# A change to a kernel

A Trainium2 kernel in Tile. Each change is traced through the code before it is run; then its result is given, and at the end why.

## The inputs

From the reference program:

~~~python
D_MODEL = 1024
BATCH = 1
SEQ = 256
DEPTH = 2
A_PAIRS = ((128, 1), (512, 4), (2048, 16))
A_GROUPS = len(A_PAIRS)
A_HEADS = 4
A_HEAD_DIM = 128
A_GROUP_WIDTH = A_HEADS * A_HEAD_DIM
A_QKV_WIDTH = A_GROUPS * A_GROUP_WIDTH
A_OUT = A_GROUP_WIDTH
A_BLOCK = 128
ROPE_THETA = 500000.0
ROT_DIM = A_HEAD_DIM // 4
B_HEAD_DIM = 128
B_HEADS = D_MODEL // B_HEAD_DIM
B_WIDTH = B_HEADS * B_HEAD_DIM
CONV_K = 4
CHUNK = 64
IN_WIDTHS = (A_QKV_WIDTH, A_QKV_WIDTH, A_QKV_WIDTH,
             3 * B_WIDTH,
             B_WIDTH,
             B_HEADS,
             B_HEADS,
             D_MODEL, D_MODEL)
N_IN = int(sum(IN_WIDTHS))
IN_SPLITS = [int(s) for s in np.cumsum(IN_WIDTHS)[:-1]]
D_FF = 2816
N_EXPERTS = 8
TOP_K = 2
D_EXPERT = 3584
N_DENSE = (DEPTH + 1) // 2
N_MOE = DEPTH // 2
DN_ALPHA = (2 * DEPTH) ** 0.25
DN_BETA = (8 * DEPTH) ** -0.25
LN_EPS = 1e-5
RMS_EPS = 1e-6
kernel_name = "hybrid_dilated_attn_gated_deltanet_moe_deepnorm"
~~~

The reference program's inputs, by name, type and shape:

~~~text
x: float32 [1, 256, 1024]
positions: int32 [1, 256]
w_in: float32 [2, 1024, 10768]
conv_w: float32 [2, 4, 3072]
a_log: float32 [2, 8]
dt_bias: float32 [2, 8]
dn_norm_w: float32 [2, 128]
w_branch_a: float32 [2, 512, 1024]
w_branch_b: float32 [2, 1024, 1024]
w_out: float32 [2, 1024, 1024]
ln1_g: float32 [2, 1024]
ln1_b: float32 [2, 1024]
ffn_w_gate: float32 [1, 1024, 2816]
ffn_w_up: float32 [1, 1024, 2816]
ffn_w_down: float32 [1, 2816, 1024]
router_w: float32 [1, 1024, 8]
moe_w_gate: float32 [1, 8, 1024, 3584]
moe_w_up: float32 [1, 8, 1024, 3584]
moe_w_down: float32 [1, 8, 3584, 1024]
ln2_g: float32 [2, 1024]
ln2_b: float32 [2, 1024]
~~~

## The kernel

This version passes the check below. Parts that the changes do not touch are left out, as marked.

~~~python
import math
from contextlib import ExitStack
import numpy as np
import concourse.bass as bass
import concourse.tile as tile
from concourse import mybir
F32 = mybir.dt.float32
F32R = mybir.dt.float32r
BF16 = mybir.dt.bfloat16
I32 = mybir.dt.int32
U32 = mybir.dt.uint32
AF = mybir.ActivationFunctionType
OP = mybir.AluOpType
AX = mybir.AxisListType
PSUM = bass.MemoryType.PSUM
P = 128
D = 1024
S = 256
DEPTH = 2
ALPHA = (2 * DEPTH) ** 0.25
LN_EPS = 1e-5
RMS_EPS = 1e-6
D_FF = 2816
NE = 8
D_EXP = 3584
NEG = -1.0e30
C_QB, C_Z, C_BA, C_GA, C_GB = 4608, 7680, 8704, 8720, 9744
INV_FREQ = (500000.0 ** (-np.arange(0, 32, 2, dtype=np.float64) / 32)).astype(np.float32)
def f32(ap):
    return ap.bitcast(F32)
def hlf(tiles):
    def f(k, t):
        x = tiles[k // 2][:, k % 2]
        return x[:, t * P:(t + 1) * P], x[:, S + t * P:S + (t + 1) * P]
    return f
class Stream:
    def __init__(self, k, raw, spl):
        self.k, self.raw_cap, self.spl_cap = k, raw, spl
        self.subs = []
        self.key = {}
        self.raw = {}
        self.split = {}
        self.n_dma = 0
        self.n_split = 0
        self.retired = 0
        self.done_subs = set()
        self.share = False
        self.tail = 8
    def caps(self, raw, spl):
        self.raw_cap, self.spl_cap = raw, spl
    def add(self, key, src, kb, n):
        first = len(self.subs)
        for h in range(0, kb, 2):
            self.subs.append((src[:, h:h + 2], n))
        self.key[key] = list(range(first, len(self.subs)))
    def dma_to(self, i):
        while self.n_dma <= min(i, len(self.subs) - 1):
            src, n = self.subs[self.n_dma]
            t = self.k.k4([P, 2, 512], name="raw")
            self.k.nc.sync.dma_start(t[:, :, :n], src)
            self.raw[self.n_dma] = t
            self.n_dma += 1
    def advance(self, need=0):
        nc = self.k.nc
        top = min(max(self.retired + self.spl_cap - 1, need), len(self.subs) - 1)
        while self.n_split <= top:
            i = self.n_split
            n = self.subs[i][1]
            self.dma_to(i)
            raw = self.raw.pop(i)
            hi = self.k.k4([P, 2, 512], F32R, name="whi")
            lo = self.k.k4([P, 2, 512], F32R, name="wlo")
            self.k.last_act = nc.scalar.copy(hi[:, :, :n], raw[:, :, :n])
            share = self.share or 2 <= len(self.subs) - 1 - i < self.tail
            m = 1 if share else 2
            self.k.last_dve = nc.vector.tensor_tensor(lo[:, :m, :n], raw[:, :m, :n], f32(hi)[:, :m, :n], op=OP.subtract)
            if share:
                nc.gpsimd.tensor_tensor(lo[:, 1, :n], raw[:, 1, :n], f32(hi)[:, 1, :n], op=OP.subtract)
            self.split[i] = (hi, lo, 2, n)
            self.n_split += 1
            self.dma_to(self.n_split + self.raw_cap - 1)
        self.dma_to(self.n_split + self.raw_cap - 1)
    def use(self, s):
        self.advance(s)
        return self.split[s]
    def retire(self, s):
        self.done_subs.add(s)
        del self.split[s]
        while self.retired in self.done_subs:
            self.done_subs.discard(self.retired)
            self.retired += 1
class Kern:
    def __init__(self, tc, A, out, dbg=None, stop=None):
        self.tc, self.nc, self.A, self.out = tc, tc.nc, A, out
        self.dbg = dbg or {}
        self.stop = stop
        self.chains = []
        self.fronts = []
        self.flags = set()
        self.unit = 0
    def add_chain(self, gen, name, gap=2, front=False):
        c = [gen, name, -100, gap]
        if front:
            self.fronts.append(c)
        else:
            self.chains.append(c)
    def step_chain(self, c):
        try:
            r = next(c[0])
        except StopIteration:
            (self.fronts if c in self.fronts else self.chains).remove(c)
            self.flags.add(c[1])
            return True
        if r is not None:
            return False
        c[2] = self.unit
        return True
    def tick(self, n=3):
        self.unit += 1
        ran = 0
        for c in list(self.fronts):
            if self.step_chain(c):
                break
        for c in list(self.chains):
            if ran >= n:
                break
# ... lines 127 to 130 left out
    def finish(self, names):
        guard = 0
        while not all(n in self.flags for n in names):
            self.unit += 1
            for c in list(self.fronts) + list(self.chains):
                self.step_chain(c)
            guard += 1
            assert guard < 10000, (names, [c[1] for c in self.chains])
    def run(self, gen, n=3):
        for _ in gen:
            self.tick(n)
    def k4(self, shape, dt=F32, name="k4"):
        return self.sp.tile(shape, dt, name=name, tag="k4", bufs=self.n4)
    def k2(self, shape, dt=F32, name="k2"):
        return self.sp.tile(shape, dt, name=name, tag="k2", bufs=self.n2)
    def xa(self, shape, name):
        return self.mp.tile(shape, F32, name=name, tag="xa", bufs=2)
    def acc(self, name="acc"):
        return self.pp.tile([P, 512], F32, name=name, tag="acc", bufs=4)
    def bg(self, name="bg"):
        return self.pp.tile([P, 512], F32, name=name, tag="bg", bufs=4)
    def small(self, shape, name, bufs=1, dt=F32):
        return self.mp.tile(shape, dt, name=name, tag=name, bufs=bufs)
    def dump(self, key, ap):
        if key in self.dbg:
            self.nc.gpsimd.dma_start(self.dbg[key], ap)
    def transpose_hl(self, src_blocks, dst, k0, t):
        nc = self.nc
        n = len(src_blocks)
        ps = self.bg("tp")
        for j, b in enumerate(src_blocks):
            nc.tensor.transpose(ps[:, j * P:(j + 1) * P], b, self.ident)
        for j in range(0, n, 2):
            v = ps[:, j * P:(j + 2) * P].rearrange("p (k c) -> p k c", c=P)
            d = dst[(k0 + j) // 2]
            hi = d[:, :, t * P:(t + 1) * P]
            self.last_act = nc.scalar.copy(hi, v)
            self.last_dve = nc.vector.tensor_tensor(d[:, :, S + t * P:S + (t + 1) * P], v, f32(hi), op=OP.subtract)
    def hl(self, kb, name):
        return [self.k4([P, 2, 512], F32R, name=name) for _ in range(kb // 2)]
    def constants(self):
        nc, A = self.nc, self.A
        cp = self.cp
        jp = cp.tile([P, P], I32, name="jp")
        nc.gpsimd.iota(jp, pattern=[[1, P]], base=0, channel_multiplier=-1)
        self.ident = cp.tile([P, P], F32, name="ident")
        nc.vector.tensor_scalar(self.ident, jp[:, :P], 0.0, None, op0=OP.is_equal)
        self.ones = cp.tile([P, P], F32, name="ones")
        nc.vector.memset(self.ones, 1.0)
        self.jp = jp
    def constants2(self):
# ... lines 182 to 184 left out
        self.triU = cp.tile([P, P], F32, name="triU")
        nc.vector.tensor_scalar(self.triU, jp[:, :P], 0.0, None, op0=OP.is_ge)
        self.triS = cp.tile([P, P], BF16, name="triS")
        nc.vector.tensor_scalar(self.triS, jp[:, :P], 0.0, None, op0=OP.is_gt)
        self.ones16 = cp.tile([P, P], BF16, name="ones16")
        nc.vector.memset(self.ones16, 1.0)
        self.mbD = cp.tile([P, P], F32, name="mbD")
        nc.vector.tensor_scalar(self.mbD, jp[:, :P], 0.0, NEG, op0=OP.is_lt, op1=OP.mult)
        self.mhalf = cp.tile([P, 16], F32, name="mhalf")
        nc.vector.memset(self.mhalf, -0.5)
    def masks(self):
# ... lines 196 to 202 left out
        for g, dil in enumerate((1, 4, 16)):
            m = cp.tile([P, S], BF16, name=f"am{g}")
            nc.vector.tensor_scalar(ok[:, 0], di, 0.0, None, op0=OP.is_lt)
            if dil == 1:
                nc.vector.tensor_scalar(ok[:, 1], di, 128.0, None, op0=OP.is_gt)
            else:
                nc.vector.tensor_scalar(mi, di, dil - 1, None, op0=OP.bitwise_and)
                nc.vector.tensor_scalar(ok[:, 1], mi, 0.0, None, op0=OP.is_gt)
# ... lines 211 to 220 left out
        nc.vector.tensor_scalar(od, pi[:, 0], 1, None, op0=OP.bitwise_and)
        nc.vector.tensor_tensor(df[:, 0], pi[:, 0], pi[:, 1], op=OP.subtract)
        nc.vector.tensor_scalar(df[:, 0], df[:, 0], 1.0, None, op0=OP.is_equal)
        nc.vector.tensor_copy(df[:, 1], od)
        self.lmask = cp.tile([P, P], BF16, name="lm")
# ... lines 226 to 231 left out
    def rope_tables(self):
# ... lines 233 to 257 left out
        self.cos2 = self.cp.tile([P, 2, 2, 16], F32, name="cos2")
        self.sin2 = self.cp.tile([P, 2, 2, 16], F32, name="sin2")
# ... lines 260 to 262 left out
        nc.vector.tensor_copy(self.sin2[:, :, 1], cs[:, :, 1])
    def behind(self, *ins):
        es = ExitStack()
        for i in ins:
            es.enter_context(self.tc.issue_after(i.ins))
        return es
    def x_parts(self, t):
        for h in range(2):
            with self.behind(*([self.last_act, self.last_dve] if h or t else [])):
                self.transpose_hl([self.x[t][:, (h * 4 + k) * P:(h * 4 + k + 1) * P] for k in range(4)], self.xhl, h * 4, t)
    def x_late(self):
        for _ in range(2):
            yield
        with self.behind(self.last_pe):
            self.x_parts(1)
    def start_up(self):
        with self.behind(self.last_act, self.last_dve):
            self.prep_layer_small(self.L)
        yield
        with self.behind(self.last_act, self.last_dve):
            self.rope_tables()
        for _ in self.masks():
            yield
    def w_in(self, l, c0, n, kg):
        return self.A["w_in"][l, kg * 512:(kg + 1) * 512, c0:c0 + n].rearrange("(k p) n -> p k n", p=P)
    def plan(self):
        W, A = self.W, self.A
        def sq(w, r0, kb, c0, n):
            return w[r0 * P:(r0 + kb) * P, c0:c0 + n].rearrange("(k p) n -> p k n", p=P)
        for l in range(DEPTH):
            wi = A["w_in"][l]
            for kg in range(2):
                W.add(("at", l, 0, 0, kg), sq(wi, 4 * kg, 4, 0, 512), 4, 512)
            for half in range(2):
                for part in range(3):
                    for kg in range(2):
                        W.add(("qb", l, half, part, kg), sq(wi, 4 * kg, 4, C_QB + part * 1024 + half * 512, 512), 4, 512)
            for g in range(3):
                for part in range(1 if g == 0 else 0, 3):
                    for kg in range(2):
                        W.add(("at", l, g, part, kg), sq(wi, 4 * kg, 4, part * 1536 + g * 512, 512), 4, 512)
                for nm, c0 in ((("z", C_Z),), (), (("ga", C_GA), ("gb", C_GB)))[g]:
                    for f in range(2):
                        for kg in range(2):
                            W.add((nm, l, f, kg), sq(wi, 4 * kg, 4, c0 + f * 512, 512), 4, 512)
            for f in range(2):
                W.add(("ba", l, f, 0), sq(A["w_branch_a"][l], 0, 4, f * 512, 512), 4, 512)
                for kg in range(2):
                    W.add(("bb", l, f, kg), sq(A["w_branch_b"][l], 4 * kg, 4, f * 512, 512), 4, 512)
            for kg in range(2):
                for f in range(2):
                    W.add(("wo", l, f, kg), sq(A["w_out"][l], 4 * kg, 4, f * 512, 512), 4, 512)
            if l % 2 == 0:
                for c in range(6):
                    n = min(512, D_FF - c * 512)
                    for nm, w in (("fg", A["ffn_w_gate"][0]), ("fu", A["ffn_w_up"][0])):
                        for kg in range(2):
                            W.add((nm, c, kg), sq(w, 4 * kg, 4, c * 512, n), 4, n)
                for kg in range(6):
                    kb = min(4, 22 - kg * 4)
                    for f in range(2):
                        W.add(("fd", kg, f), sq(A["ffn_w_down"][0], 4 * kg, kb, f * 512, 512), kb, 512)
            else:
                prev = None
                for e in range(NE):
                    for c in range(7):
                        for nm, w in (("mg", A["moe_w_gate"][0, e]), ("mu", A["moe_w_up"][0, e])):
                            for kg in range(2):
                                W.add((nm, e, c, kg), sq(w, 4 * kg, 4, c * 512, 512), 4, 512)
                        if prev:
                            for f in range(2):
                                W.add(("md",) + prev + (f,), sq(A["moe_w_down"][0, prev[0]], 4 * prev[1], 4, f * 512, 512), 4, 512)
                        prev = (e, c)
                for f in range(2):
                    W.add(("md",) + prev + (f,), sq(A["moe_w_down"][0, prev[0]], 4 * prev[1], 4, f * 512, 512), 4, 512)
    def gemm(self, keys, accs, x, first=True, last=True, tiles=(0, 1)):
        nc, W = self.nc, self.W
        subs = [(s, k0) for key, k0 in keys for k0, s in zip(range(k0, 99, 2), W.key[key])]
        for i, (s, k0) in enumerate(subs):
            hi, lo, kb, n = W.use(s)
            for kk in range(kb):
                st = first and i == 0 and kk == 0
                en = last and i == len(subs) - 1 and kk == kb - 1
                for t in tiles:
                    xh, xl = x(k0 + kk, t)
                    o = accs[t][:, :n]
                    nc.tensor.matmul(o, lhsT=xh, rhs=hi[:, kk, :n], start=st, stop=False)
                    nc.tensor.matmul(o, lhsT=xh, rhs=lo[:, kk, :n], start=False, stop=False)
                    nc.tensor.matmul(o, lhsT=xl, rhs=hi[:, kk, :n], start=False, stop=en)
                if kk == kb - 1:
                    W.retire(s)
                yield
    def gemm_hold(self, groups, accs, x, first=True):
        nc, W = self.nc, self.W
        subs = [[(s, k) for key, k0 in g for k, s in zip(range(k0, 99, 2), W.key[key])] for g in groups]
        order = sorted((s, j, k) for j, g in enumerate(subs) for s, k in g)
        for t in range(2):
            for s, j, k0 in order:
                hi, lo, kb, n = W.use(s)
                for kk in range(kb):
                    st = first and (s, k0) == subs[j][0] and kk == 0
                    en = (s, k0) == subs[j][-1] and kk == kb - 1
                    xh, xl = x(k0 + kk, t)
                    o = accs[t][j][:, :n]
                    nc.tensor.matmul(o, lhsT=xh, rhs=hi[:, kk, :n], start=st, stop=False)
                    nc.tensor.matmul(o, lhsT=xh, rhs=lo[:, kk, :n], start=False, stop=False)
                    self.last_pe = nc.tensor.matmul(o, lhsT=xl, rhs=hi[:, kk, :n], start=False, stop=en)
                if t == 1:
                    W.retire(s)
                yield
            yield t
    def hold(self, groups, accs, x, done, first=True):
        for r in self.gemm_hold(groups, accs, x, first):
            if r is None:
                self.tick()
            else:
                done(r)
    def load_layer_small(self, l, q):
        nc, A = self.nc, self.A
        L = {}
# ... lines 383 to 387 left out
        def bc(v, n):
            return bass.AP(tensor=v.tensor, offset=v.offset, ap=[[0, P], [1, n]])
# ... lines 390 to 395 left out
    def prep_layer_small(self, L):
        nc = self.nc
        L["w16p"] = self.narrow_parts(L["w16"], 16)
        ps = self.bg("cwT")
        nc.tensor.transpose(ps[:, :96], L["cw"], self.ident[:96, :96])
        L["cwT"] = self.small([P, 96], "cwT", 1)
        nc.scalar.copy(L["cwT"], ps[:, :96])
        nc.scalar.activation(L["al"][:, 0], L["al"][:, 0], AF.Exp)
    def narrow(self, w, n, name, t):
# ... lines 405 to 410 left out
        fold = self.small([2 * n, n], "fold", 2)
        nc.scalar.copy(r, ps[:2 * n, :S])
        nc.vector.tensor_tensor(fold, self.ident[:2 * n, :n], self.ident[:2 * n, n:2 * n], op=OP.add)
        yield
# ... lines 415 to 420 left out
    def narrow_parts(self, w, n):
        nc = self.nc
        p = self.small([P, 8, 2 * n], f"wn{n}", 1, F32R)
        nc.scalar.copy(p[:, :, :n], w)
        nc.vector.tensor_tensor(p[:, :, n:], w, f32(p)[:, :, :n], op=OP.subtract)
        return p
    def beta_decay(self, L):
# ... lines 428 to 462 left out
        G = self.small([P, 2, 8], "G", 1)
        nc.vector.tensor_copy(G, ps[:, 0:16].rearrange("p (t h) -> p t h", t=2))
        ex = self.small([P, 2, 8], "eG", 1)
        et = self.small([P, 2, 8], "eT", 1)
        nc.vector.tensor_tensor(et, ps[:, 16:32].rearrange("p (t h) -> p t h", t=2), G, op=OP.subtract)
        nc.scalar.activation(et, et, AF.Exp)
        nc.scalar.activation(ex, G, AF.Exp, scale=1.0)
        nc.vector.tensor_scalar(ex, ex, -1.0, None, op0=OP.mult)
        L.update(beta=beta, G=G, neG=ex, eT=et)
    def qb_gemm(self, l, half, part, L):
        nc, W = self.nc, self.W
        a = [self.acc("qb0"), self.acc("qb1")]
        subs = [(s, 4 * kg + 2 * i) for kg in range(2) for i, s in enumerate(W.key["qb", l, half, part, kg])]
        for s, k0 in subs:
            hi, lo, kb, n = W.use(s)
            for kk in range(2):
                k = k0 + kk
                for b in range(4):
                    o = a[b // 2][:, (b % 2) * S:(b % 2 + 1) * S]
                    w = slice(b * P, (b + 1) * P)
                    nc.tensor.matmul(o, lhsT=hi[:, kk, w], rhs=self.xhl[k // 2][:, k % 2, :S],
                                     start=(k == 0 and b % 2 == 0), stop=False,
                                     skip_group_check=True)
                    nc.tensor.matmul(o, lhsT=hi[:, kk, w], rhs=self.xhl[k // 2][:, k % 2, S:], start=False, stop=False,
                                     skip_group_check=True)
                    nc.tensor.matmul(o, lhsT=lo[:, kk, w], rhs=self.xhl[k // 2][:, k % 2, :S], start=False, stop=(k == 7),
                                     skip_group_check=True)
                if kk == 1:
# ... lines 491 to 494 left out
        for j in range(2):
            nc.scalar.copy(cvs[:, 2 * j:2 * j + 2, 4:], a[j].rearrange("p (b i) -> p b i", b=2))
        for b in range(4):
            cv = cvs[:, b, 1:]
            self.add_chain(self.conv(L, half, part, b, cv), ("conv", l, half, part, b), 1, front=True)
        yield
    def conv(self, L, half, part, b, cv):
# ... lines 502 to 504 left out
        y = self.mp.tile([P, S], F32, name="cy", tag="cy", bufs=3)
        th = self.mp.tile([P, S], F32, name="cth", tag="cth", bufs=3)
# ... lines 507 to 511 left out
        if part == 2:
            dst = L["vT", half][:, b]
            nc.vector.scalar_tensor_tensor(dst, th, 1.0, y, op0=OP.add, op1=OP.mult)
        else:
            for c in range(2):
                nc.vector.scalar_tensor_tensor(L["kq", half, c][:, b, 1 - part], th[:, c * P:(c + 1) * P], 1.0,
                                               y[:, c * P:(c + 1) * P], op0=OP.add, op1=OP.mult)
    def wait(self, *names):
        while not all(n in self.flags for n in names):
            yield "wait"
    def stats(self, l, L, half):
        nc = self.nc
        yield from self.wait(*[("conv", l, half, p, b) for p in range(2) for b in range(4)], ("bd", l))
        H = [P, 4, P]
        ss = self.small([P, 2, 2, 4], "ss", 2)
        for c in range(2):
            for j in range(2):
# ... lines 529 to 531 left out
                if (c, j) == (0, 0):
                    kt = self.k2(H, name="kt")
                    nc.scalar.copy(kt, ps.rearrange("p (h i) -> p h i", h=4))
                    L["kt", half] = kt
                sq = self.k2(H, name="sq")
# ... lines 537 to 555 left out
    def pin(self, f, *a, **kw):
        return self.tc.keep_in_program_order(f(*a, **kw))
    def diagonal(self, l, L, half):
        nc = self.nc
        n = 16
        q = nc.sync
        def blocks(t, h):
            return bass.AP(tensor=t.tensor, offset=t.offset + h * P, ap=[[n * 4 * P + n, P // n], [4 * P, n], [1, n]])
# ... lines 564 to 574 left out
        for _ in range(self.Y0):
            yield
        for j in range(n - 1):
# ... lines 578 to 581 left out
            if j == 0:
                self.tc.keep_in_program_order(r)
            nc.vector.tensor_tensor(X[:, j + 1:, :j + 1], X[:, j + 1:, :j + 1], tmp[:, :m, :j + 1], op=OP.subtract)
            if j % self.YK == 0:
                yield
        for _ in range(self.Y1):
# ... lines 588 to 596 left out
        for _ in range(self.Y2):
            yield
    def delta(self, l, L, half, c):
# ... lines 600 to 605 left out
        H = [P, 4, P]
# ... lines 607 to 618 left out
        for h in range(4):
            nc.vector.scalar_tensor_tensor(dec[:, h], ps[:, h * P:(h + 1) * P],
                                           L["G"][:, c, half * 4 + h:half * 4 + h + 1], self.mbD,
                                           op0=OP.subtract, op1=OP.add)
        nc.scalar.activation(dec, dec, AF.Exp)
        if c == 1:
            nc.gpsimd.tensor_tensor(qE, qE, kq[:, :, 1], op=OP.mult)
        yield
        LT = self.k2(H, name="LT")
        AT = self.k2(H, name="AT")
        for hp in range(2):
# ... lines 630 to 640 left out
            yield
        self.pin(nc.sync.dma_start, self.lx[half, c], LT.rearrange("p h i -> p (h i)"))
        self.flags.add(("LT", l, half, c))
        yield from self.wait(("diag", l, half))
        Dm = L["Dm", half, c]
        E = self.k2(H, name="E")
# ... lines 647 to 775 left out
    def rope(self, x, L, l, g, part):
# ... lines 777 to 779 left out
        for t in range(2):
            xr = x[:, t].rearrange("p (h d) -> p h d", h=4)[:, :, :32].rearrange("p h (j i) -> p h j i", j=2)
            a = self.mp.tile(A4, F32, name="ra", tag="ra", bufs=2)
            b = self.mp.tile(A4, F32, name="rb", tag="rb", bufs=2)
# ... lines 784 to 798 left out
    def attention(self, l, L, g):
# ... lines 800 to 805 left out
        O = self.k4([P, 2, 512], name="O")
        nm = self.small([P, 4], "nm", 3)
        pr = []
        for t in range(2):
            K = P * (t + 1)
# ... lines 811 to 851 left out
    def combine(self, l, L):
        nc = self.nc
        M = self.small([P, 2, 4], "cM", 1)
# ... lines 855 to 869 left out
        H = [P, 4, P]
# ... lines 871 to 883 left out
    def nat(self, keys, x):
        a = [self.acc("n0"), self.acc("n1")]
        yield from self.gemm(keys, a, x)
        return a
# ... lines 888 to 901 left out
    def gate_gemm(self, l, nm, f, L):
        nc = self.nc
        a = yield from self.nat([((nm, l, f, kg), 4 * kg) for kg in range(2)], hlf(self.xhl))
        for t in range(2):
            if f == 0:
                L[nm, t] = self.k4([P, D], name=nm)
            nc.scalar.activation(L[nm, t][:, f * 512:(f + 1) * 512], a[t], AF.Tanh, scale=0.5)
        yield
# ... lines 910 to 926 left out
    def merge_t(self, L, f, t):
        yield "later"
        if t == 0:
            self.mT += self.hl(4, "mT")
        self.transpose_hl([L["ga", t][:, (f * 4 + k) * P:(f * 4 + k + 1) * P] for k in range(4)], self.mT, f * 4, t)
    def norm_stats(self, t, eps):
        nc = self.nc
        x = self.x[t]
        st = self.small([P, 2, 6], "bnst", 2)
        for h in range(2):
            nc.vector.bn_stats(st[:, h], x[:, h * 512:(h + 1) * 512])
        mv = self.small([P, 4], "bnmv", 2)
        nc.vector.bn_aggr(mv[:, 0:2], st)
        nc.vector.tensor_scalar(mv[:, 2:3], mv[:, 1:2], eps, None, op0=OP.add)
        nc.gpsimd.tensor_tensor(mv[:, 3:4], mv[:, 2:3], self.mhalf[:, 0:1], op=OP.pow)
        return mv
    def layer_norm(self, t, eps, g, b, dst):
        nc = self.nc
        x = self.x[t]
        mv = self.norm_stats(t, eps)
        for h in range(2):
            s = slice(h * 512, (h + 1) * 512)
            nc.vector.scalar_tensor_tensor(x[:, s], x[:, s], mv[:, 0:1], g[:, s], op0=OP.subtract, op1=OP.mult)
            nc.vector.scalar_tensor_tensor(x[:, s], x[:, s], mv[:, 3:4], b[:, s], op0=OP.mult, op1=OP.add)
            self.transpose_hl([x[:, (h * 4 + k) * P:(h * 4 + k + 1) * P] for k in range(4)], dst, h * 4, t)
    def ln_params(self, which, l, q):
        out = []
        for s in "gb":
            t = self.k4([P, D], name="ln" + s)
            v = self.A[f"ln{which}_{s}"][l]
            q.dma_start(t, bass.AP(tensor=v.tensor, offset=v.offset, ap=[[0, P], [1, D]]))
            out.append(t)
        return out
    def layer(self, l):
        nc = self.nc
        L = self.L
        if l:
            self.prep_layer_small(L)
        for half in range(2):
            for c in range(2):
                L["kq", half, c] = self.k4([P, 4, 2, P], name="kq")
        if l == 0:
            self.add_chain(self.x_late(), ("x",), 1)
        self.run(self.at_gemm(l, 0, 0, L))
        if l == 0:
            self.add_chain(self.start_up(), ("start",), 3)
        self.W.caps(*self.CAP_MID)
        self.add_chain(self.beta_decay(L), ("bd", l), 2)
        for half in range(2):
            L["vT", half] = self.k4([P, 4, S], name="vT")
            for part in range(3):
                self.W.share = True
                self.run(self.qb_gemm(l, half, part, L))
                self.W.share = False
            self.add_chain(self.stats(l, L, half), ("stats", l, half), 2)
            for c in range(2):
                self.add_chain(self.delta(l, L, half, c), ("delta", l, half, c), 2)
            self.add_chain(self.diagonal(l, L, half), ("diag", l, half), 2)
        for g in range(3):
            for part in range(1 if g == 0 else 0, 3):
                self.run(self.at_gemm(l, g, part, L))
            if g == 0:
# ... lines 989 to 1002 left out
        self.x = self.load_x(l)
        self.W.caps(*(self.CAP_WO1 if l else self.CAP_WO))
        wa = {t: [self.acc("wo"), self.acc("wo")] for t in range(2)}
        self.finish([("mrg", l, f, t) for f in range(2) for t in range(2)])
        def done(t):
            if l and t == 0:
                self.W.caps(*self.CAP_MOE0)
            for f in range(2):
                xs = self.x[t][:, f * 512:(f + 1) * 512]
                nc.vector.scalar_tensor_tensor(xs, xs, 2.0 * ALPHA, wa[t][f], op0=OP.mult, op1=OP.add)
            self.layer_norm(t, 4 * LN_EPS, g1, b1, self.xhl)
            self.dump(f"x1_{l}_{t}", self.x[t])
        self.W.share = bool(l)
        self.hold([[(("wo", l, f, kg), 4 * kg) for kg in range(2)] for f in range(2)], wa, hlf(self.mT), done)
    def ffn(self):
# ... lines 1018 to 1022 left out
        for c in range(6):
# ... lines 1024 to 1029 left out
            def up(t, au):
                nc.vector.tensor_tensor(gs[t][:, :n], gs[t][:, :n], au[:, :n], op=OP.mult)
                self.add_chain(self.ffn_t(gs[t], ht, t), ("ffn", c, t), 1, front=True)
            if c == 0:
                a = {t: [self.acc("fg"), self.acc("fu")] for t in range(2)}
                def done(t):
                    nc.scalar.activation(gs[t][:, :n], a[t][0][:, :n], AF.Silu)
                    up(t, a[t][1])
                self.hold(kg_, a, xk, done)
                self.W.caps(*self.CAP_FFN)
            else:
                ag = [self.acc("fg0"), self.acc("fg1")]
                self.run(self.gemm(kg_[0], ag, xk))
# ... lines 1043 to 1056 left out
        self.finish([("ffn", kg, t) for kg in (4, 5) for t in range(2)])
        self.W.caps(*self.CAP_FD)
        def done(t):
            for f in range(2):
                xs = self.x[t][:, f * 512:(f + 1) * 512]
                nc.vector.scalar_tensor_tensor(xs, xs, ALPHA, acc[t][f], op0=OP.mult, op1=OP.add)
            self.layer_norm(t, LN_EPS, g2, b2, self.xhl)
            nc.gpsimd.dma_start(self.xd[t * P:(t + 1) * P, :], self.x[t])
            self.dump(f"x2_0_{t}", self.x[t])
        self.hold([[(("fd", kg, f), 4 * kg) for kg in (4, 5)] for f in range(2)], acc, hk, done, first=False)
    def ffn_t(self, g, ht, t):
        nc = self.nc
        yield "later"
        n = 2 * len(ht)
        ps = self.bg("tp")
        for j in range(n):
            nc.tensor.transpose(ps[:, j * P:(j + 1) * P], g[:, j * P:(j + 1) * P], self.ident)
        for j in range(len(ht)):
            v = ps[:, j * S:(j + 1) * S].rearrange("p (k c) -> p k c", c=P)
            hi = ht[j][:, :, t * P:(t + 1) * P]
            nc.scalar.copy(hi, v)
            nc.vector.tensor_tensor(ht[j][:, :, S + t * P:S + (t + 1) * P], v, f32(hi), op=OP.subtract)
    def route(self):
        nc = self.nc
# ... lines 1081 to 1085 left out
        self.ioP = cp.tile([P, P], F32, name="ioP")
        nc.gpsimd.iota(self.ioP, pattern=[[1, P]], base=0, channel_multiplier=0, allow_small_or_imprecise_dtypes=True)
        with self.behind(self.last_act, self.last_dve):
            rp = self.narrow_parts(rw, 8)
        mx = self.small([P, 2, 8], "mx")
# ... lines 1091 to 1095 left out
        for t in range(2):
# ... lines 1097 to 1102 left out
            yield
            hi = self.k4([P, D], F32R, name="xnh")
            lo = self.k4([P, D], F32R, name="xnl")
            nc.scalar.copy(hi, self.x[t])
            nc.vector.tensor_tensor(lo, self.x[t], f32(hi), op=OP.subtract)
            self.xn[0].append(hi)
            self.xn[1].append(lo)
        ps = self.bg("rank")
        nc.tensor.matmul(ps[:, 0:8], lhsT=self.triS, rhs=sel[:, 0], start=True, stop=True)
# ... lines 1112 to 1120 left out
        pw = self.small([P, 2, 2], "pw")
        nc.vector.tensor_tensor(pw[:, :, 1], mx[:, :, 1], mx[:, :, 0], op=OP.subtract)
        nc.scalar.activation(pw[:, :, 1], pw[:, :, 1], AF.Exp)
        nc.vector.tensor_scalar(pw[:, :, 0], pw[:, :, 1], 1.0, None, op0=OP.add)
# ... lines 1125 to 1127 left out
        for t in range(2):
            nc.vector.tensor_tensor(gt[:, t], sel[:, t], first[:, t], op=OP.subtract)
            nc.vector.tensor_scalar(gt[:, t], gt[:, t], pw[:, t, 1:2], None, op0=OP.mult)
            nc.vector.scalar_tensor_tensor(gt[:, t], first[:, t], pw[:, t, 0:1], gt[:, t], op0=OP.mult, op1=OP.add)
# ... lines 1132 to 1141 left out
    def place(self, pr):
        nc = self.nc
        self.Pt[pr] = self.k2([P, 2, 2, P], F32R, name="Pt")
        for e in range(2):
            for t in range(2):
                nc.vector.tensor_scalar(self.Pt[pr][:, t, e], self.ioP, self.rk[:, t, 2 * pr + e:2 * pr + e + 1], None,
                                        op0=OP.is_equal)
    def gather(self, pr):
        nc = self.nc
        if pr not in self.Pt:
            self.place(pr)
        tiles = []
        for d in range(8):
            if d % 2 == 0:
                tiles.append(self.k4([P, 2, 512], F32R, name="xe"))
            ps = self.bg("xe")
            for j in range(2):
                for t in range(2):
                    nc.tensor.matmul(ps[:, j * S:(j + 1) * S], lhsT=self.xn[j][t][:, d * P:(d + 1) * P],
                                     rhs=self.Pt[pr][:, t].rearrange("p e c -> p (e c)"),
                                     start=(t == 0), stop=(t == 1))
            nc.scalar.copy(tiles[-1][:, d % 2], ps)
            if d == 7:
                self.xe[pr] = tiles
            yield
    def slots(self, e):
# ... lines 1168 to 1175 left out
        PT = self.mp.tile([P, S], F32R, name="PT", tag="PT", bufs=2)
        gs = self.small([P, 1], "gs", 2)
        nc.scalar.copy(PT, ps[:, :S])
        nc.vector.tensor_copy(gs, ps[:, S + e:S + e + 1])
        self.PT[e] = (PT, gs)
        yield
    def hidden_t(self, h, key):
        nc = self.nc
        yield "later"
        ps = self.bg("ht")
        for j in range(4):
            o, cs = ps[:, j * P:(j + 1) * P], slice(j * P, (j + 1) * P)
            if isinstance(h, list):
                for t in range(2):
                    nc.tensor.matmul(o, lhsT=h[t][:, cs], rhs=f32(self.Pt[0])[:, t, 0], start=(t == 0), stop=(t == 1))
            else:
                nc.tensor.transpose(o, h[:, cs], self.ident)
        ht = self.k4([P, 4, S], F32R, name="hte")
        v = ps.rearrange("p (k c) -> p k c", c=P)
        nc.scalar.copy(ht[:, :, :P], v)
        nc.vector.tensor_tensor(ht[:, :, P:], v, f32(ht)[:, :, :P], op=OP.subtract)
        self.ht[key] = ht
    def scatter(self, e, f, oe):
        nc = self.nc
        PT, gs = self.PT[e]
        hi = self.k2([P, 512], F32R, name="oh")
        lo = self.k2([P, 512], F32R, name="ol")
        nc.scalar.activation(hi, oe, AF.Copy, scale=gs)
        nc.vector.scalar_tensor_tensor(lo, oe, gs, f32(hi), op0=OP.mult, op1=OP.subtract)
        yield
        for t in range(2):
            ps = self.bg("sc")
            nc.tensor.matmul(ps, lhsT=PT[:, t * P:(t + 1) * P], rhs=hi, start=True, stop=False)
            nc.tensor.matmul(ps, lhsT=PT[:, t * P:(t + 1) * P], rhs=lo, start=False, stop=True)
            ys = self.x[t][:, f * 512:(f + 1) * 512]
            nc.vector.tensor_tensor(ys, ys, ps, op=OP.add)
            yield
    def down(self, e, c):
        if c == 0:
            self.oe = [self.bg("oe"), self.bg("oe")]
        self.finish([("ht", e, c)])
        ht = self.ht.pop((e, c))
        def xf(k, t):
            return ht[:, k - 4 * c, :P], ht[:, k - 4 * c, P:]
        for f in range(2):
            yield from self.gemm([(("md", e, c, f), 4 * c)], {0: self.oe[f]}, xf, first=(c == 0), last=(c == 6), tiles=(0,))
            if c == 6:
                self.add_chain(self.scatter(e, f, self.oe[f]), ("scat", e, f), 1)
    def expert(self, e, c, nm):
        a = self.acc(nm)
        xf = hlf(self.xe[e // 2])
        yield from self.gemm([((nm, e, c, kg), 4 * kg) for kg in range(2)], {e % 2: a}, xf, tiles=(e % 2,))
        return a
    def dense(self):
        nc = self.nc
        xk = hlf(self.xhl)
        keys = [[((nm, 0, 0, kg), 4 * kg) for kg in range(2)] for nm in ("mg", "mu")]
        g = [self.k2([P, 512], name="mgd") for _ in range(2)]
        a = {t: [self.acc("mg")] for t in range(2)}
        def done(t):
            nc.scalar.activation(g[t], a[t][0], AF.Tanh, scale=0.5)
            nc.vector.scalar_tensor_tensor(g[t], g[t], 1.0, a[t][0], op0=OP.add, op1=OP.mult)
        self.hold(keys[:1], a, xk, done)
        self.W.share = False
        self.W.caps(*self.CAP_MOE)
        b = [self.acc("mu") for _ in range(2)]
        self.run(self.gemm(keys[1], b, xk))
        for t in range(2):
            nc.vector.scalar_tensor_tensor(g[t], g[t], 0.5, b[t], op0=OP.mult, op1=OP.mult)
        self.finish([("route",)])
        self.add_chain(self.hidden_t(g, (0, 0)), ("ht", 0, 0), 1, front=True)
    def moe(self):
        nc = self.nc
        self.Pt, self.xe, self.PT, self.ht = {}, {}, {}, {}
        self.add_chain(self.route(), ("route",), 1)
        self.dense()
        prev = (0, 0)
        for e in range(NE):
            self.add_chain(self.slots(e), ("slots", e), 1)
            for c in range(0 if e else 1, 7):
                if e % 2 == 1 and c == 4 and e < NE - 1:
                    self.add_chain(self.gather(e // 2 + 1), ("gather", e // 2 + 1), 1)
                if c == 0 and e % 2 == 0:
                    self.finish([("gather", e // 2)])
                res = {}
                def go(nm):
                    res[nm] = yield from self.expert(e, c, nm)
                self.run(go("mg"))
                g = self.k2([P, 512], name="mgs")
                nc.scalar.activation(g, res["mg"], AF.Silu)
                if (e, c) == (NE - 1, 5):
                    self.W.caps(*self.CAP_END)
                self.run(go("mu"))
                nc.vector.tensor_tensor(g, g, res["mu"], op=OP.mult)
                self.add_chain(self.hidden_t(g, (e, c)), ("ht", e, c), 1, front=True)
                self.run(self.down(*prev))
                prev = (e, c)
        self.run(self.down(*prev))
        self.finish([("scat", e, f) for e in range(NE) for f in range(2)])
        self.overflow()
        g2, b2 = self.ln_params(2, 1, nc.sync)
        self.last_norm(g2, b2)
    def last_norm(self, g, b):
        nc = self.nc
        mv = [self.norm_stats(t, LN_EPS) for t in range(2)]
        for t in range(2):
            x = self.x[t]
            nb = self.small([P, 1], "nb", 2)
            nc.vector.scalar_tensor_tensor(nb, mv[t][:, 0:1], -1.0, mv[t][:, 3:4], op0=OP.mult, op1=OP.mult)
            for h in range(2):
                s = slice(h * 512, (h + 1) * 512)
                nc.scalar.activation(x[:, s], x[:, s], AF.Identity, bias=nb, scale=mv[t][:, 3:4])
                nc.vector.tensor_tensor(x[:, s], x[:, s], g[:, s], op=OP.mult)
                (nc.vector if h else nc.gpsimd).tensor_tensor(x[:, s], x[:, s], b[:, s], op=OP.add)
                nc.sync.dma_start(self.out[0, t * P:(t + 1) * P, s], x[:, s])
    def overflow(self):
        tc, nc, A = self.tc, self.nc, self.A
        n = nc.values_load(self.cnti[0:1, 0:1], min_val=0, max_val=S)
        rk = self.small([P, 2, 8], "rk2")
        gt = self.small([P, 2, 8], "gt2")
        tm = self.small([P, 2, 2, 8], "rt2")
        nc.vector.tensor_scalar(rk, self.rk, -float(P), None, op0=OP.add)
        nc.vector.tensor_copy(gt, self.gt)
        with tc.If(n > P):
            with tc.For_i(0, NE, 1) as e:
                def w(nm, r0, c0):
                    return A[nm][0, bass.ds(e, 1), r0:r0 + 256, c0:c0 + 512].rearrange("o (k p) n -> p (o k) n", p=P)
                def load(nm, r0, c0):
                    ts = [self.k4([P, 2, 512], name="raw") for _ in range(2)]
                    for j, t in enumerate(ts):
                        nc.sync.dma_start(t, w(nm, r0 + 256 * j, c0))
                    return ts
                p2 = self.k4([P, 2, P], name="p2")
                for t in range(2):
                    nc.vector.tensor_scalar(p2[:, t], self.ioP, rk[:, t, 0:1], None, op0=OP.is_equal)
# ... lines 1311 to 1313 left out
                for t in range(2):
                    nc.tensor.matmul(ps[:, S:S + 1], lhsT=p2[:, t], rhs=gt[:, t, 0:1], start=(t == 0), stop=(t == 1))
                pt = self.k4([P, S + 1], name="pt2")
                nc.vector.tensor_copy(pt, ps[:, :S + 1])
                xe = self.k4([P, 8, P], name="xe2")
                for d in range(8):
                    ps = self.bg("xe")
                    for j in range(2):
                        for t in range(2):
                            nc.tensor.matmul(ps[:, :P], lhsT=f32(self.xn[j][t])[:, d * P:(d + 1) * P], rhs=p2[:, t],
                                             start=(j == 0 and t == 0), stop=(j == 1 and t == 1))
                    nc.vector.tensor_copy(xe[:, d], ps[:, :P])
                oe = [self.bg("oe"), self.bg("oe")]
                for c in range(7):
# ... lines 1328 to 1337 left out
                    nc.vector.tensor_tensor(g, g, a["moe_w_up"], op=OP.mult)
                    ps = self.bg("ht")
                    for j in range(4):
                        nc.tensor.transpose(ps[:, j * P:(j + 1) * P], g[:, j * P:(j + 1) * P], self.ident)
                    ht = self.k2([P, 4, P], name="ht2")
                    nc.scalar.copy(ht, ps.rearrange("p (k c) -> p k c", c=P))
                    for f in range(2):
                        wt = load("moe_w_down", c * 512, f * 512)
                        for kk in range(4):
                            nc.tensor.matmul(oe[f], lhsT=ht[:, kk], rhs=wt[kk // 2][:, kk % 2], start=(c == 0 and kk == 0),
                                             stop=(c == 6 and kk == 3))
                for f in range(2):
                    o = self.k2([P, 512], name="o2")
                    nc.vector.tensor_scalar(o, oe[f], pt[:, S:S + 1], None, op0=OP.mult)
                    for t in range(2):
                        ps = self.bg("sc")
                        nc.tensor.matmul(ps, lhsT=pt[:, t * P:(t + 1) * P], rhs=o, start=True, stop=True)
                        ys = self.x[t][:, f * 512:(f + 1) * 512]
                        nc.vector.tensor_tensor(ys, ys, ps, op=OP.add)
                for j, v in enumerate((rk, gt)):
                    nc.vector.tensor_copy(tm[:, j], v)
                    nc.vector.tensor_copy(v[:, :, 0:7], tm[:, j, :, 1:8])
    def load_x(self, l):
        x = [self.xa([P, D], f"x{t}") for t in range(2)]
        for t in range(2):
            src = self.A["x"][0] if l == 0 else self.xd
            self.nc.gpsimd.dma_start(x[t], src[t * P:(t + 1) * P, :])
        return x
    def build(self):
        tc, nc, A = self.tc, self.nc, self.A
        self.n4, self.n2 = 36, 16
        self.Y0, self.YK, self.Y1, self.Y2 = 2, 3, 3, 3
        self.CAP_MID = (6, 4)
        self.CAP_WO = (6, 9)
        self.CAP_FFN = (8, 5)
        self.CAP_FD = (6, 7)
        self.CAP_WO1 = (6, 10)
        self.CAP_MOE0 = (12, 5)
        self.CAP_MOE = (12, 5)
        self.CAP_END = (12, 5)
        with ExitStack() as es:
            self.cp = es.enter_context(tc.tile_pool(name="consts", bufs=1))
            self.mp = es.enter_context(tc.tile_pool(name="misc", bufs=1))
            self.pp = es.enter_context(tc.tile_pool(name="psum", bufs=1, space=PSUM))
            xd = es.enter_context(tc.tile_pool(name="xd", bufs=1, space=bass.MemoryType.DRAM))
            self.xd = xd.tile([S, D], F32, name="xd")
            hc = [(h, c) for h in range(2) for c in range(2)]
            self.lx = {k: xd.tile([P, 4 * P], F32, name=f"lx{k[0]}{k[1]}") for k in hc}
            self.dx = {k: xd.tile([P, 4 * P], F32, name=f"dx{k[0]}{k[1]}") for k in hc}
            self.sp = es.enter_context(tc.tile_pool(name="slots", bufs=1))
            self.W = Stream(self, 6, 6)
            self.plan()
            self.x = [self.xa([P, D], f"x{t}") for t in range(2)]
            for h in range(2):
                nc.sync.dma_start(self.x[0][:, h * 512:(h + 1) * 512], A["x"][0, :P, h * 512:(h + 1) * 512])
            self.W.dma_to(1)
            nc.sync.dma_start(self.x[1], A["x"][0, P:, :])
            self.W.dma_to(3)
            self.L = self.load_layer_small(0, nc.sync)
            self.pos = self.small([P, 2], "pos", 1, I32)
            with nc.allow_non_contiguous_dma(reason="positions"):
                nc.sync.dma_start(self.pos, A["positions"][0].rearrange("(t p) -> p t", p=P))
            self.xhl = self.hl(8, "xhl")
            self.bT = [None, None]
            self.constants()
            self.x_parts(0)
            self.constants2()
            self.W.advance()
            self.layer(0)
            if self.stop == "l0":
                return self.end()
            self.ffn()
            if self.stop == "f0":
                return self.end()
            self.layer(1)
            if self.stop == "l1":
                return self.end()
            self.moe()
    def end(self):
        for t in range(2):
            self.nc.gpsimd.dma_start(self.out[0, t * P:(t + 1) * P, :], self.x[t])
_INS = ["x", "positions", "w_in", "conv_w", "a_log", "dt_bias", "dn_norm_w", "w_branch_a", "w_branch_b", "w_out",
        "ln1_g", "ln1_b", "ffn_w_gate", "ffn_w_up", "ffn_w_down", "router_w", "moe_w_gate", "moe_w_up",
        "moe_w_down", "ln2_g", "ln2_b"]
def kernel(**inputs):
# ... lines 1423 to 1426 left out
    for name in _INS:
        a = np.ascontiguousarray(inputs[name])
        arrays["in_" + name] = a
        aps[name] = nc.dram_tensor("in_" + name, a.shape, mybir.dt.from_np(a.dtype), kind="ExternalInput").ap()
    out = nc.dram_tensor("out_x", (1, S, D), F32, kind="ExternalOutput").ap()
# ... lines 1432 to 1436 left out
~~~

## The check

Each version is built for the chip and then run in the instruction-level simulator with its race detector on. The run must end, and the outputs must be finite and agree with the reference within bounds. A version can fail by a data race, a semaphore race, a deadlock, NaN or inf, wrong values, a read of memory that it has not written, or a refusal by the build. The simulator fills memory that was never written with NaN and refuses most reads of bytes that still belong to an earlier tile. Tile gives a tile its slot at its first write; tiles of one tag take their slots in the order in which the code first writes them, while other ready work may be reordered; a deadlock over slots is found when the kernel is built. The race detector takes semaphore waits and drains, with what follows from them, as order. Queue order serves between TensorE's matmuls and transposes, except in the row-tile case below; on another engine it does not order a compute instruction's write after an earlier compute instruction's read, whatever the distance. It also counts as data races, when nothing orders them, two engines on one PSUM bank and 32-partition quadrant, reads included; two matmuls from different row tiles of one tiling mode into one bank and quadrant; and two Pool instructions in which different Q7 cores both read or both write the same 16 partitions, the cores being counted from each operand's start partition. A wait on an engine's compute instruction covers its earlier compute instructions. Most reads of SBUF or PSUM bytes last written under another tensor's name are refused, padding included.

## Change 1, to the kernel above

~~~diff
--- before.py
+++ after.py
@@ -45,7 +45,8 @@
         self.retired = 0
         self.done_subs = set()
         self.share = False
-        self.tail = 8
+        self.moe = 0
+        self.SHARE, self.HALVES = 3, 3
     def caps(self, raw, spl):
         self.raw_cap, self.spl_cap = raw, spl
     def add(self, key, src, kb, n):
@@ -56,26 +57,39 @@
     def dma_to(self, i):
         while self.n_dma <= min(i, len(self.subs) - 1):
             src, n = self.subs[self.n_dma]
-            t = self.k.k4([P, 2, 512], name="raw")
-            self.k.nc.sync.dma_start(t[:, :, :n], src)
+            q = self.k.nc.sync
+            if self.n_dma >= self.moe and self.n_dma % self.HALVES == 0:
+                t = [self.k.k2([P, 512], name="rawh") for _ in range(2)]
+                for k in range(2):
+                    q.dma_start(t[k][:, :n], src[:, k])
+            else:
+                t = self.k.k4([P, 2, 512], name="raw")
+                q.dma_start(t[:, :, :n], src)
             self.raw[self.n_dma] = t
             self.n_dma += 1
     def advance(self, need=0):
-        nc = self.k.nc
+        k, nc = self.k, self.k.nc
         top = min(max(self.retired + self.spl_cap - 1, need), len(self.subs) - 1)
         while self.n_split <= top:
             i = self.n_split
             n = self.subs[i][1]
             self.dma_to(i)
             raw = self.raw.pop(i)
-            hi = self.k.k4([P, 2, 512], F32R, name="whi")
-            lo = self.k.k4([P, 2, 512], F32R, name="wlo")
-            self.k.last_act = nc.scalar.copy(hi[:, :, :n], raw[:, :, :n])
-            share = self.share or 2 <= len(self.subs) - 1 - i < self.tail
-            m = 1 if share else 2
-            self.k.last_dve = nc.vector.tensor_tensor(lo[:, :m, :n], raw[:, :m, :n], f32(hi)[:, :m, :n], op=OP.subtract)
-            if share:
-                nc.gpsimd.tensor_tensor(lo[:, 1, :n], raw[:, 1, :n], f32(hi)[:, 1, :n], op=OP.subtract)
+            hi = k.k4([P, 2, 512], F32R, name="whi")
+            lo = k.k4([P, 2, 512], F32R, name="wlo")
+            share = self.share or (i >= self.moe and i % self.SHARE == 0)
+            if isinstance(raw, list):
+                parts = [(raw[j][:, None], j, j + 1) for j in range(2)]
+                for r, a, b in parts:
+                    k.last_act = nc.scalar.copy(hi[:, a:b, :n], r[:, :, :n])
+            else:
+                k.last_act = nc.scalar.copy(hi[:, :, :n], raw[:, :, :n])
+                parts = [(raw[:, j:j + 1], j, j + 1) for j in range(2)] if share else [(raw, 0, 2)]
+            for r, a, b in parts:
+                ins = (nc.gpsimd if share and a else nc.vector).tensor_tensor(lo[:, a:b, :n], r[:, :, :n],
+                                                                              f32(hi)[:, a:b, :n], op=OP.subtract)
+                if not (share and a):
+                    k.last_dve = ins
             self.split[i] = (hi, lo, 2, n)
             self.n_split += 1
             self.dma_to(self.n_split + self.raw_cap - 1)
@@ -324,6 +338,7 @@
                         W.add(("fd", kg, f), sq(A["ffn_w_down"][0], 4 * kg, kb, f * 512, 512), kb, 512)
             else:
                 prev = None
+                W.moe = len(W.subs)
                 for e in range(NE):
                     for c in range(7):
                         for nm, w in (("mg", A["moe_w_gate"][0, e]), ("mu", A["moe_w_up"][0, e])):
@@ -1263,8 +1278,6 @@
                 self.run(go("mg"))
                 g = self.k2([P, 512], name="mgs")
                 nc.scalar.activation(g, res["mg"], AF.Silu)
-                if (e, c) == (NE - 1, 5):
-                    self.W.caps(*self.CAP_END)
                 self.run(go("mu"))
                 nc.vector.tensor_tensor(g, g, res["mu"], op=OP.mult)
                 self.add_chain(self.hidden_t(g, (e, c)), ("ht", e, c), 1, front=True)
@@ -1371,10 +1384,9 @@
         self.CAP_WO = (6, 9)
         self.CAP_FFN = (8, 5)
         self.CAP_FD = (6, 7)
-        self.CAP_WO1 = (6, 10)
-        self.CAP_MOE0 = (12, 5)
-        self.CAP_MOE = (12, 5)
-        self.CAP_END = (12, 5)
+        self.CAP_WO1 = (9, 10)
+        self.CAP_MOE0 = (18, 5)
+        self.CAP_MOE = (18, 5)
         with ExitStack() as es:
             self.cp = es.enter_context(tc.tile_pool(name="consts", bufs=1))
             self.mp = es.enter_context(tc.tile_pool(name="misc", bufs=1))
~~~

### Trace

1. The hunks, in order.
- `__init__`: `tail` goes; `moe = 0`, `SHARE = HALVES = 3` come.
- `dma_to`: subs with index ≥ `moe` and divisible by 3 load into two `k2` tiles `rawh` [P,512], two sync DMAs, instead of one `k4` tile.
- `advance`: handles list-valued `raw`; `share` also holds for MoE subs divisible by 3; touches `whi`, `wlo` (tag `k4`), ScalarE, VectorE, GpSimd.
- `plan`: `W.moe = len(W.subs)`.
- `moe`: the `CAP_END` switch goes.
- `build`: raw caps 6→9 (`CAP_WO1`), 12→18 (`CAP_MOE0`, `CAP_MOE`). No PSUM tile and no `bufs` changes: `n4, n2 = 36, 16`.

2. Is `moe` set before use? `self.plan()` runs before `self.W.dma_to(1)`. Subs per layer: at 4, qb 24, at 32, z 8, ga/gb 16, ba/bb 12, wo 8 = 104. Dense FFN: fg/fu 48, fd 5·4+2 = 22. So `moe` = 104+70+104 = 278. The first half-loaded sub is 279. MoE subs number 56·12 = 672; the last index is 949. All MoE subs have n = 512.

3. Shapes and writers. `src` is [P,2,512]; `src[:, k]` is [P,512] into `t[k][:, :n]`, f32 to f32, no cast, 2 KiB, equal to the existing `k2` size (`mgs` [P,512]). In the list case both copies write `hi[:, 0:1]` and `hi[:, 1:2]`. The index is divisible by 3 and ≥ `moe`, so `share` is true: VectorE writes `lo[:, 0:1]`, GpSimd `lo[:, 1:2]`. Non-list with share: parts (0,1),(1,2) cover both halves; without share (0,2) covers all. Every byte `gemm` reads is written. The GpSimd operands are all SBUF and start at partition 0. Its neighbour on that queue is the same op on other tiles; the Trainium skill, "GPSIMD Engine Reference", states that core k serves partitions 16k to 16k+15, so no two cores meet on one group. `raw[j][:, None]` is new indexing; its builder support cannot be seen.

4. The removed block. `CAP_END` equalled `CAP_MOE`, so its removal drops nothing. The lost `tail` sharing moves work between engines only.

5. How many raws are live? `dma_to(self.n_split + self.raw_cap - 1)` leaves subs `n_split` to `n_split+17` loaded: 18 consecutive indices, 6 divisible by 3. That is 12 `k4` tiles, as before, and 12 `k2` tiles out of 16. At a boundary the 18th load may be traced just after the split of sub i; that raw's release depends only on the copy and subtract already traced, so the slot returns. Four `k2` slots remain for tiles held across later code.

6. `k4` in steady state: raw 12, split 5·2 = 10, unchanged from the passing version. No growth there.

7. `k4` at `CAP_WO1` = (9,10). The wo subs of layer 1 are 270–277. With `retired` = 270 in the t = 0 pass, `top` = 279: splits 270–279 hold 20 tiles. Raws 280–288: halves at 282, 285, 288, so 6 `k4` raws and 6 `k2`. The old count was 6 raws. Equal. Before reaching `moe`, raws are all `k4`: at the first `W.use(270)` one `advance` runs to 279, starting from a window under the previous cap, `CAP_MID` = (6, 4). In that loop the raw window of 9 overlaps indices below 278 while fewer splits exist. At `n_split` = 275 the splits are 10 tiles and raws 275–283 are 7 `k4`; at 279, 18 plus 6 (280,281,283,284,286,287); at 280, 20 plus 6. The peak stays 26.

8. `done(0)` sets (18,5) while `retired` = 270. The next `W.use` in the t = 1 pass calls `advance`, whose last line loads up to 280+17 = 297: `k4` raws 12, beside 20 split tiles before retirement. The old code did the same with 280–291, 12 raws. Those loads wait for slots freed as wo subs retire through matmuls that need no further load. The `k2` side holds 12 `rawh` (282 … 297). Parts of `branch` and `delta` are left out; `done` itself takes no `k2` tile.

9. `k2` in `dense` and `route`: `mgd` ×2 plus 12 = 14. `Pt[0]` (2 KiB) from `place` makes 15. Lines of `route` and `slots` are partly left out; further `k2` use there cannot be counted.

10. `k2` in the expert loop. Per (e,c): `mgs` is written after the mg gemm and read last by `hidden_t`, a front chain that yields once and then transposes, within the first ticks of `down(*prev)` or its `finish`. One `mgs` is live at a time. `Pt[pr]` is released after its last reader: `gather` and, presumably in the left-out `slots`, at experts 2pr and 2pr+1. `gather(e//2+1)` at e odd, c = 4 places the next `Pt`; `slots(e)` for the old one was added at the start of e and is traced by then. `Pt[0]` is also read by `hidden_t` (0,0), early. `overflow` uses `p2`, not `Pt`, in its printed lines.

11. Worst trip: e = 2, c = 0 (any e ≥ 1). Order: mg, `mgs`, mu, `hidden_t` added, `down(1,6)`. f = 0 gemm ends, `scatter(1,0)` is added; it writes `oh`, `ol`, yields, reads them over two further steps. The f = 0 gemm has 4 yields, so `hidden_t` (front, two ticks) has already been traced and `mgs` released by trace order. f = 1 gemm takes 4 ticks; `scatter(1,0)` needs steps: write, t = 0, t = 1. The gap test in `tick` is left out; with gap 1 and a step per tick it ends its reads in three ticks, before `scatter(1,1)` is added. Count: 12 + `Pt[1]` + 2 = 15. Then `scatter(1,1)` runs in the 8 ticks of the next mg gemm, done before `mgs`. If both scatters overlapped by one step the count would be 12+1+4 = 17; if the gap allows only every second tick, writes at tick 1, t = 0 at tick 3, and t = 1 at tick 5 coincides with the first step of `scatter(1,1)`, where list order puts `scatter(1,0)` first. The count stays at 15, or 16 with one stray tile.

12. Does the wait for a slot close a cycle? A `rawh` load waits for any free `k2` slot. Since the tiles live by trace order number at most 16, each first write has a slot whose releasing readers precede it in program order.

13. `overflow`: by then all subs up to 949 are split and retired, no `rawh` remains; `mgs`, `ht2`, `o2` have the `k2` slots.

14. Ordering: each new DMA and op is on Tile tiles with tracked dependencies; two writers of `lo` touch disjoint halves, and GpSimd reads `hi[:, 1:2]` after the second ScalarE copy through the tracked read-after-write.

15. Weighing. Values are the same hi/lo split. The riskiest new access is the `rawh` first write in `dma_to`, holding 12 of 16 `k2` slots; `self.n_dma % self.HALVES == 0` with cap 18 bounds it at 12, and printed users add 3. A slot deadlock at build remains possible through unseen `k2` tiles in `layer`, `route` or `slots`; a refusal of `[:, None]` ranks second. The forecast is a pass.

Verdict before the run: it passes the check (chance of passing: 66 in 100).

### Result

The version passed the check.

## Why change 1 passed

A near version deadlocked:

~~~text
DeadlockException: Deadlock detected!
Tile rawh_9671 (needed by I-9673, InstDMACopy from kernel.py::64) is waiting for a slot of tag 'k2' of pool 'slots' (bufs=16); all of that tag's slots are held by rawh_9423, rawh_9424, rawh_9439, rawh_9440, rawh_9456, rawh_9457, rawh_9541, rawh_9542, rawh_9547, rawh_9548, rawh_9553, rawh_9554, rawh_9559, rawh_9560, rawh_9607, rawh_9608.
If the tiles on a line above must be live at the same time, raise bufs= for their tag or give some of them another tag.
  line 1447, in kernel: with tile.TileContext(nc) as tc:
~~~

From that version to this one:

~~~diff
--- before.py
+++ after.py
@@ -47,5 +47,5 @@
         self.share = False
         self.moe = 0
-        self.SHARE, self.HALVES = 3, 2
+        self.SHARE, self.HALVES = 3, 3
     def caps(self, raw, spl):
         self.raw_cap, self.spl_cap = raw, spl
@@ -1279,6 +1279,4 @@
                 g = self.k2([P, 512], name="mgs")
                 nc.scalar.activation(g, res["mg"], AF.Silu)
-                if (e, c) == (NE - 1, 5):
-                    self.W.caps(*self.CAP_END)
                 self.run(go("mu"))
                 nc.vector.tensor_tensor(g, g, res["mu"], op=OP.mult)
@@ -1390,5 +1388,4 @@
         self.CAP_MOE0 = (18, 5)
         self.CAP_MOE = (18, 5)
-        self.CAP_END = (12, 5)
         with ExitStack() as es:
             self.cp = es.enter_context(tc.tile_pool(name="consts", bufs=1))
~~~

The tight place is tag `k2` (`self.n4, self.n2 = 36, 16`). `advance` ends with `self.dma_to(self.n_split + self.raw_cap - 1)`, so under the cap (18, 5) 18 subs are loaded ahead of their split. Each MoE sub chosen by `self.n_dma % self.HALVES == 0` takes two `rawh` tiles, held until the copy and subtract in a later `advance` have read them.

With `self.SHARE, self.HALVES = 3, 3`, any 18 consecutive indices hold 6 such subs: 12 `k2` tiles, leaving 4 for other `k2` tiles such as `mgd`, `mgs`, `Pt`, `oh` and `ol`. The other 12 subs take 12 `k4` tiles, as under the old cap of 12.

The near version had `3, 2`: 9 subs in the window, 18 tiles for 16 slots. Its message shows this: all 16 slots are held by `rawh` tiles, 8 pairs, and `rawh_9671` waits, likely the first tile of the ninth pair. The splits that would free a slot are traced after that load. The message does not print the rest of the cycle.

The rule is stated by the message: tiles of one tag that must be live together may not outnumber `bufs`. The count comes from the code. A run on the chip: not run.

The trace in hindsight. Step 5 decided it: 18 indices, 6 divisible by 3, 12 of 16 slots. The counts in steps 2, 7, 8 and 11 hold on recount (`moe` = 278, last index 949, peak 26, 15 live).

Step 3 has one false sentence: "Its neighbour on that queue is the same op on other tiles". After the split of sub 279, `done(0)` traces the GpSimd `OP.pow` of `norm_stats`. Its operands also start at partition 0, so the finding stands.

Steps 8 to 12 rested partly on left-out lines (`layer`, `route`, `slots`, `tick`); step 10 guessed the reader in `slots`. The pass settles that unseen `k2` tiles fit and that the build accepts `raw[j][:, None]`.

To carry over. When a change deepens a prefetch window or moves part of it to another pool tag, count the tiles of each tag that the window holds (cap, share of indices, tiles per index), add the tag's other tiles held across that code, and compare the total with `bufs`.
